# A change to a kernel

A Trainium2 kernel in Tile for eight cores. Each change is traced through the code before it is run; then its result is given, and at the end why.

## The inputs

From the reference program:

~~~python
D_MODEL = 1024
BATCH = 1
SEQ = 2048
DEPTH = 1
GLA_HEADS = 4
GLA_V_W = D_MODEL // 2
GLA_DV = GLA_V_W // GLA_HEADS
GLA_DK = GLA_DV // 2
GLA_QK_W = GLA_HEADS * GLA_DK
GLA_GATE_RANK = 16
GLA_LOGIT_NORM = 16.0
GLA_CHUNK = 64
RWKV_HEAD = 64
RWKV_W = D_MODEL // 2
RWKV_HEADS = RWKV_W // RWKV_HEAD
RWKV_DECAY_LORA = 64
RWKV_AAA_LORA = 64
RWKV_GATE_LORA = 128
RWKV_GN_EPS = RWKV_HEAD * 1e-5
GLA_SPLITS = (GLA_QK_W, GLA_QK_W, GLA_V_W, GLA_V_W, GLA_GATE_RANK, GLA_GATE_RANK)
RWKV_SPLITS = (RWKV_W, RWKV_W, RWKV_W, RWKV_DECAY_LORA, RWKV_AAA_LORA, RWKV_GATE_LORA)
GLA_PROJ_W = sum(GLA_SPLITS)
RWKV_PROJ_W = sum(RWKV_SPLITS)
GATE_PROJ_W = 2 * D_MODEL
N_PROJ = GLA_PROJ_W + RWKV_PROJ_W + GATE_PROJ_W
D_FF = ((8 * D_MODEL // 3) + 63) // 64 * 64
CONV_W = 3
NORM_EPS = 1e-6
HEAD_NORM_EPS = 1e-5
kernel_name = "bidir_gla_rwkv7_gated_hybrid"
~~~

The reference program's inputs, by name, type and shape, before any split over the cores:

~~~text
x: bfloat16 [1, 2048, 1024]
norm1_g: bfloat16 [1, 1024]
w_in: bfloat16 [1, 1024, 5408]
gla_wa2_f: bfloat16 [1, 16, 256]
gla_ba_f: bfloat16 [1, 256]
gla_wa2_b: bfloat16 [1, 16, 256]
gla_ba_b: bfloat16 [1, 256]
gla_norm_g: bfloat16 [1, 512]
gla_proj: bfloat16 [1, 512, 1024]
rwkv_mu_prev: bfloat16 [1, 1792]
rwkv_mu_next: bfloat16 [1, 1792]
rwkv_w0_f: bfloat16 [1, 512]
rwkv_w2_f: bfloat16 [1, 64, 512]
rwkv_w0_b: bfloat16 [1, 512]
rwkv_w2_b: bfloat16 [1, 64, 512]
rwkv_a0: bfloat16 [1, 512]
rwkv_a2: bfloat16 [1, 64, 512]
rwkv_g2: bfloat16 [1, 128, 512]
rwkv_k_k: bfloat16 [1, 512]
rwkv_k_a: bfloat16 [1, 512]
rwkv_r_k: bfloat16 [1, 8, 64]
rwkv_ln_w: bfloat16 [1, 512]
rwkv_ln_b: bfloat16 [1, 512]
rwkv_proj: bfloat16 [1, 512, 1024]
w_out: bfloat16 [1, 1024, 1024]
norm2_g: bfloat16 [1, 1024]
ffn_up: bfloat16 [1, 1024, 5504]
ffn_conv_w: bfloat16 [1, 3, 5504]
ffn_conv_b: bfloat16 [1, 5504]
ffn_down: bfloat16 [1, 2752, 1024]
norm_f_g: bfloat16 [1024]
~~~

## The kernel

This version passes the check below. Parts that the changes do not touch are left out, as marked.

~~~python
import numpy as np
import ml_dtypes
import concourse.bass as bass
from concourse import mybir
DBG = None
F32 = mybir.dt.float32
BF = mybir.dt.bfloat16
AF = mybir.ActivationFunctionType
OP = mybir.AluOpType
KAPPA = float(np.exp(-0.5))
DFF = 2752
LV = (2, 4, 8, 16, 32, 64)
NW = 6
def input_shard_spec():
    return {}
CW = {}
def _consts():
    i = np.arange(128)
    s, t = i[:, None], i[None, :]
    out = {"ident": s == t}
    same = s // 64 == t // 64
    out["bd1"] = same
    out["cen"] = (s == t) - same / 64.0
    out["ones"] = np.ones((128, 128))
    for d in (0, 1):
        lt = (s < t) if d == 0 else (s > t)
        le = (s <= t) if d == 0 else (s >= t)
        out["mA%d" % d] = np.concatenate([le, lt], 1)
        out["m1T%d" % d] = le & (s // 2 == t // 2)
        lv = []
        for m in LV:
            blk = (s // (2 * m) == t // (2 * m)) & (s // m != t // m)
            low = (s > t) if d == 0 else (s < t)
            lv.append((blk & low) | (s == t))
        out["lv%d" % d] = np.concatenate(lv, 1)
        out["mG%d" % d] = le & same
    off = 0
    arrs = []
    for k, v in out.items():
        CW[k] = (off, v.shape[1])
        off += v.shape[1]
        arrs.append(np.asarray(v, np.float32))
    return np.ascontiguousarray(np.concatenate(arrs, 1)).astype(ml_dtypes.bfloat16)
class Mem:
    def __init__(self, lo, hi):
        self.blk = [(lo, hi)]
        self.cur = lo
        self.used = 0
        self.peak = 0
    def get(self, n):
        n = (n + 31) // 32 * 32
        fit = [b for b in self.blk if b[1] - b[0] >= n]
        if not fit:
            return None
        if n >= 6000:
            lo, hi = fit[-1]
            st = hi - n
        else:
            nxt = [b for b in fit if b[0] >= self.cur] or fit
            lo, hi = nxt[0] if n <= 1100 else min(fit, key=lambda b: b[1] - b[0])
            st = lo
            if n <= 1100:
                self.cur = st + n
        self.blk.remove((lo, hi))
        if st > lo:
            self.blk.append((lo, st))
        if st + n < hi:
            self.blk.append((st + n, hi))
        self.blk.sort()
        self.used += n
        self.peak = max(self.peak, self.used)
        return st, n
    def put(self, off, n):
        self.used -= n
        self.blk.append((off, off + n))
        self.blk.sort()
        m = []
        for b in self.blk:
            if m and m[-1][1] == b[0]:
                m[-1] = (m[-1][0], b[1])
            else:
                m.append(b)
        self.blk = m
def kernel(tc, ins, outs):
    nc = tc.nc
    out = outs[0]
    V, A, G, PE, SP = nc.vector, nc.scalar, nc.gpsimd, nc.tensor, nc.sync
    pid = nc.partition_id()
# ... lines 89 to 91 left out
    def dbg(name, ap):
        if DBG is not None:
            dt_ = nc.dram_tensor("dbg_" + name, list(ap.shape), ap.dtype)
            SP.dma_start(out=dt_[tuple(slice(None) for _ in ap.shape)], in_=ap)
            DBG.append(name)
    from contextlib import ExitStack
    with ExitStack() as es:
        cst = es.enter_context(tc.sbuf_pool(name="cst", bufs=1))
        psp = es.enter_context(tc.psum_pool(name="psp", bufs=1))
        KC = cst.tile([128, cn.shape[1]], BF, name="KC")
        kdram = nc.inline_tensor(cn, name="kconst")
        def K(k):
            return KC[:, CW[k][0]:CW[k][0] + CW[k][1]]
        ident = K("ident")
        S1 = cst.tile([128, 128], BF, name="S1")
        w2 = cst.tile([64, 2, 512], BF, name="w2")
        a2 = cst.tile([128, 512], BF, name="a2")
        wa2 = cst.tile([32, 2, 256], BF, name="wa2")
        g2t = cst.tile([128, 512], BF, name="g2t")
        Pc = cst.tile([128, 92], F32, name="Pc")
        S1b = cst.tile([128, 128], BF, name="S1b")
        def sm(name, n, p=128, dt=F32):
            return cst.tile([p, n], dt, name=name)
# ... lines 115 to 126 left out
        em = sm("em", 2, 1)
        scl = cst.tile([128, 2, 2, 4], F32, name="scl")
        ssq = sm("ssq", 8)
        rkb = cst.tile([128, 4, 128], BF, name="rkb")
        vv = cst.tile([128, 2, 3, 4], F32, name="vv")
        hg = cst.tile([128, 4, 6], F32, name="hg")
        cw = cst.tile([128, 4, 44], F32, name="cw")
        hr = cst.tile([128, 10, 16], BF, name="hr")
        eg = cst.tile([128, 8, 2], BF, name="eg")
        TOT = 148 * 1024
        big = es.enter_context(tc.sbuf_pool(name="big", bufs=1))
        mem = Mem(0, TOT)
        wmem = Mem(TOT, TOT + NW * 4096)
        meta = {}
        cnt = [0]
        def al(name, shape, dt=BF):
            n = int(np.prod(shape[1:])) * (4 if dt == F32 else 2)
            g = mem.get(n)
            assert g is not None, ("sbuf", name, n, mem.used, mem.blk)
            cnt[0] += 1
            t = big.tile(list(shape), dt, name="%s_%d" % (name, cnt[0]), offset=g[0])
            meta[id(t)] = (t, g)
            return t
        def fr(*ts):
            for t in ts:
                _, g = meta.pop(id(t))
                (wmem if g[0] >= TOT else mem).put(*g)
        lowp = [False]
        def ps(shape=(128, 512), dt=F32):
            if lowp[0]:
                return psp.tile(list(shape), dt, name="pl", tag="pl", bufs=2)
            return psp.tile(list(shape), dt, name="ps", tag="ps", bufs=6)
        dcs = es.enter_context(ExitStack())
        dcp = dcs.enter_context(tc.sbuf_pool(name="dcp", bufs=1))
        def dc(name):
            return dcp.tile([128, 4, 128], BF, name=name, tag="dc", bufs=20)
        xo = al("xo", [128, 2, 1024])
        xh = al("xh", [1, 2, 1024])
        SP.dma_start(out=xo[:], in_=x[0, bass.ds(pid * 256, 256), :].rearrange("(n p) d -> p n d", p=128))
        A.dma_start(out=KC[:, 0:512], in_=kdram[:, 0:512])
        A.dma_start(out=xh[:, 0, :], in_=x[0, bass.ds((pid * 256 + 2047) % 2048, 1), :])
        A.dma_start(out=xh[:, 1, :], in_=x[0, bass.ds((pid * 256 + 256) % 2048, 1), :])
        edge = np.ones((8, 2), np.float32)
        edge[0, 0] = 0.0
        edge[7, 1] = 0.0
        A.dma_start(out=em[:], in_=nc.inline_tensor(edge, name="k_edge")[bass.ds(pid, 1), :])
        wq = []
        def wsrc(src, c0_, n):
            wq.append((lambda w_, s=src, c=c0_, m=n: SP.dma_start(out=w_[:, :, 0:m], in_=s[:, c:c + m].rearrange("(b p) c -> p b c", p=128)), [128, 8, 256]))
        def wrow(src, r0, nrow=256):
            def f(w_, s=src, r=r0, m=nrow):
                if m == 256:
                    SP.dma_start(out=w_[:], in_=s[r:r + 256, :].rearrange("(b p) c -> p b c", p=128))
                else:
                    SP.dma_start(out=w_[:, 0, :], in_=s[r:r + 128, :])
                    SP.dma_start(out=w_[0:m - 128, 1, :], in_=s[r + 128:r + m, :])
            wq.append((f, [128, 2, 1024]))
        for c in (3104, 2080, 2336, 1568, 1824, 2592, 2848):
            wsrc(w_in[0], c, 256)
        wsrc(w_in[0], 1536, 32)
        for c in (0, 256, 512, 768, 1024, 1280):
            wsrc(w_in[0], c, 256)
        for q in range(8):
            wsrc(w_in[0], 3360 + q * 256, 256)
        for nm in ("gla_proj", "rwkv_proj", "w_out"):
            for q in range(4 if nm == "w_out" else 2):
                wrow(ins[nm][0], q * 256)
        for q in range(11):
            for hf in (0, 1):
                wsrc(ins["ffn_up"][0], hf * DFF + q * 256, min(256, DFF - q * 256))
        for q in range(11):
            wrow(ins["ffn_down"][0], q * 256, 256 if q < 10 else 192)
        wl = []
        wi = [0]
        wcap = [NW]
        wlive = [0]
        def wfill():
            while len(wl) < len(wq) and wlive[0] < wcap[0]:
                f, shp = wq[len(wl)]
                g = wmem.get(4096) or (mem.get(4096) if wcap[0] > NW else None)
                if g is None:
                    break
                cnt[0] += 1
                t = big.tile(shp, BF, name="w%d" % len(wl), offset=g[0])
                meta[id(t)] = (t, g)
                f(t)
                wl.append(t)
                wlive[0] += 1
        def wnext():
            wfill()
            t = wl[wi[0]]
            wi[0] += 1
            return t
        def wdone(*ts):
            for t in ts:
                fr(t)
                wlive[0] -= 1
            wfill()
        wfill()
        SP.dma_start(out=KC[:, 512:], in_=kdram[:, 512:])
        gfb = al("gfb", [128, 1024])
        SP.dma_start(out=gfb[:], in_=ins["norm_f_g"][:].rearrange("(o c) -> o c", o=1).to_broadcast([128, 1024]))
        before = np.zeros((8, 8, 2, 2), np.float32)
        for i in range(8):
            before[i, :i, 0] = 1.0
            before[i, i + 1:, 1] = 1.0
        pm = cst.tile([128, 2, 8, 4], F32, name="pm")
        SP.dma_start(out=pm[:, 0].rearrange("p r k -> p (r k)"), in_=nc.inline_tensor(before.reshape(8, 32), name="k_before")[bass.ds(pid, 1), :].to_broadcast([128, 32]))
        G.memset(S1[:], 0.0)
        G.memset(S1b[:], 0.0)
        def prm(e, S, row, ap):
            e.dma_start(out=S[row:row + ap.shape[-1] // 128, :], in_=ap.rearrange("o (r c) -> (o r) c", c=128))
        for e, row, nm in ((G, 0, "norm1_g"), (G, 8, "rwkv_mu_prev"), (G, 22, "rwkv_mu_next"), (G, 36, "rwkv_w0_f"), (A, 40, "rwkv_w0_b"),
# ... lines 240 to 248 left out
        for row, nm in ((4, "rwkv_ln_w"), (8, "rwkv_ln_b"), (12, "gla_ba_f"), (14, "gla_ba_b"), (16, "norm2_g"), (32, "gla_norm_g")):
            prm(G, S1b, row, ins[nm][:, :])
        G.dma_start(out=S1b[0:4, :], in_=ins["rwkv_r_k"][0].rearrange("(r q) c -> r (q c)", q=2))
        S23 = []
        for i in range(2):
            St_ = cst.tile([88, 128], BF, name="S%d" % (2 + i))
# ... lines 255 to 266 left out
        V.tensor_scalar(out=pm[:, 1], in0=pm[:, 0], scalar1=-1.0, scalar2=1.0, op0=OP.mult, op1=OP.add)
        def pc(i, lo=0, hi=128):
            return Pc[lo:hi, i:i + 1]
        load = {"V": 0.0, "A": 0.0}
        def evac(o, i, n, scale=None, eng=None):
            tv, ta = 75 + n / 0.96, 75 + n / 1.2 + (80 if scale is not None else 0)
            if eng is None:
                eng = A if load["A"] + ta <= load["V"] + tv else V
            load["A" if eng is A else "V"] += ta if eng is A else tv
            if eng is A:
                A.activation(out=o, in_=i, func=AF.Copy, scale=1.0 if scale is None else scale)
            elif scale is None:
                V.tensor_copy(out=o, in_=i)
            else:
                V.tensor_scalar(out=o, in0=i, scalar1=scale, scalar2=None, op0=OP.mult)
        def dep(a, b):
            tc.add_manual_dep(a.ins, b.ins.name, mybir.DependencyInfo(mybir.DependencyClass.NoSync, mybir.DependencyReason.DATA), reason="act table")
        lastA = [None]
        def lnset(after=None):
            ld = A.preload_act_table_set("natural_log_exp_and_others")
            if after is not None:
                dep(ld, after)
            lastA[0] = ld
        def ln(**kw):
            i = A.activation(func=AF.Ln, **kw)
            if lastA[0] is not None:
                dep(i, lastA[0])
            return i
        lnset()
        def rms(sqs, n, name):
            pv = ps((128, n))
            for m in range(8):
                PE.matmul(pv[:], lhsT=K("ones"), rhs=sqs[:, m, :], start=m == 0, stop=m == 7)
            rs = al(name, [128, n], F32)
            ln(out=rs[:], in_=pv[:], scale=1.0 / 1024, bias=c_eps[:])
            A.activation(out=rs[:], in_=rs[:], func=AF.Exp, scale=-0.5)
            return rs
        so = al("so", [128, 4, 256])
        sgt = al("sgt", [128, 16, 256])
        xT = al("xT", [128, 8, 258])
        hT = al("hT", [128, 8, 258])
        for s in (0, 1):
            V.tensor_scalar(out=xh[:, s, :], in0=xh[:, s, :], scalar1=em[0:1, s:s + 1], scalar2=None, op0=OP.mult)
        sq = al("sq", [128, 8, 258])
        ph = ps((128, 16, 2), BF)
        for b in range(8):
            for s in (0, 1):
                PE.transpose(ph[:, b * 2 + s, 0:1], xh[0:1, s, b * 128:(b + 1) * 128], ident[0:1, 0:1])
        for s in (0, 1):
            V.tensor_copy(out=xT[:, :, 257 * s], in_=ph[:].rearrange("p (b s) o -> p b s o", s=2)[:, :, s, 0])
        for b4 in (0, 1):
            tp = ps((128, 4, 256), BF)
            for b in range(4):
                for n in (0, 1):
                    PE.transpose(tp[:, b, n * 128:(n + 1) * 128], xo[:, n, (b4 * 4 + b) * 128:(b4 * 4 + b + 1) * 128], ident)
            sl = slice(b4 * 4, b4 * 4 + 4)
            if b4 == 0:
                A.copy(out=xT[:, sl, 1:257], in_=tp[:])
                A.activation(out=sq[:, sl, :], in_=xT[:, sl, :], func=AF.Square)
            else:
                V.tensor_copy(out=xT[:, sl, 1:257], in_=tp[:])
                V.tensor_tensor(out=sq[:, sl, :], in0=xT[:, sl, :], in1=xT[:, sl, :], op=OP.mult)
        fr(xh)
        pp = ps((128, 92), BF)
        PE.transpose(pp[:, 0:56], S1[0:56, :], ident[0:56, 0:56])
        V.tensor_copy(out=Pc[:, 0:56], in_=pp[:, 0:56])
        rs1 = rms(sq, 258, "rs1")
        for b in range(8):
            V.scalar_tensor_tensor(out=hT[:, b, :], in0=xT[:, b, :], scalar=pc(b), in1=rs1[:], op0=OP.mult, op1=OP.mult)
        fr(sq, rs1, xT)
        V.tensor_tensor(out=c0[:], in0=Pc[:, 8:22], in1=Pc[:, 22:36], op=OP.add)
        V.tensor_scalar(out=c0[:], in0=c0[:], scalar1=-1.0, scalar2=1.0, op0=OP.mult, op1=OP.add)
        V.tensor_scalar(out=hw[:], in0=Pc[:, 36:48], scalar1=0.5, scalar2=None, op0=OP.mult)
        V.tensor_scalar(out=ka5[:], in0=Pc[:, 52:56], scalar1=0.5, scalar2=None, op0=OP.mult)
        V.tensor_scalar(out=ka1[:], in0=Pc[:, 52:56], scalar1=-0.5, scalar2=1.0, op0=OP.mult, op1=OP.add)
        def proj(w_, cc, n, lo, N):
            p = ps((128, N))
            for b in range(8):
                PE.matmul(p[0:n, :], lhsT=w_[:, b, cc:cc + n], rhs=hT[:, b, lo:lo + N], start=b == 0, stop=b == 7)
            return p
        def mix(p, ti, o):
            t_ = al("mt", [128, 256], F32)
            A.activation(out=t_[:], in_=p[:, 1:257], func=AF.Copy, scale=c0[:, ti:ti + 1])
            V.scalar_tensor_tensor(out=t_[:], in0=p[:, 0:256], scalar=pc(8 + ti), in1=t_[:], op0=OP.mult, op1=OP.add)
            V.scalar_tensor_tensor(out=o, in0=p[:, 2:258], scalar=pc(22 + ti), in1=t_[:], op0=OP.mult, op1=OP.add)
            fr(t_)
        sl_ = al("s_l", [128, 256])
        sg_ = al("s_g", [128, 256])
        w_ = wnext()
        mix(proj(w_, 0, 128, 0, 258), 12, sl_[:])
        mix(proj(w_, 128, 128, 0, 258), 13, sg_[:])
        wdone(w_)
        def proj4(name, t0):
            o = al(name, [128, 4, 256])
            for q in (0, 1):
                w_ = wnext()
                for m in (0, 1):
                    mix(proj(w_, m * 128, 128, 0, 258), t0 + q * 2 + m, o[:, q * 2 + m, :])
                wdone(w_)
            return o
        km = proj4("km", 4)
        A.activation(out=sl_[0:64, :], in_=sl_[0:64, :], func=AF.Tanh)
        A.activation(out=sg_[:], in_=sg_[:], func=AF.Tanh, scale=0.5)
        V.tensor_scalar(out=sg_[:], in0=sg_[:], scalar1=0.5, scalar2=0.5, op0=OP.mult, op1=OP.add)
# ... lines 371 to 391 left out
        def ch(t):
            return t.rearrange("p j (c t) -> p (j c) t", t=128)
        Gs_ = [None, None]
        cms = [None, None]
        for d in (0, 1):
# ... lines 397 to 402 left out
            E_ = V if d == 0 else G
# ... lines 404 to 410 left out
        V.tensor_tensor(out=sqk[:], in0=kkr[:], in1=kkr[:], op=OP.mult)
# ... lines 412 to 419 left out
        V.tensor_copy(out=Pc[:, 56:92], in_=pp2[:])
        V.tensor_scalar(out=gng[:], in0=Pc[:, 88:92], scalar1=0.5, scalar2=None, op0=OP.mult)
# ... lines 422 to 453 left out
        V.tensor_tensor(out=km[:], in0=tk_[:], in1=km[:], op=OP.mult)
        V.scalar_tensor_tensor(out=kkr[:], in0=kkr[:], scalar=-1.0, in1=inv[:], op0=OP.mult, op1=OP.mult)
        V.tensor_scalar(out=tk_[:], in0=tha[:], scalar1=-0.5, scalar2=-0.5, op0=OP.mult, op1=OP.add)
        V.tensor_tensor(out=tk_[:], in0=tk_[:], in1=kkr[:], op=OP.mult)
# ... lines 458 to 478 left out
        G.tensor_tensor(out=rkm[:], in0=rm[:], in1=km[:], op=OP.mult)
# ... lines 480 to 493 left out
        def totok(name, src):
            o = al(name, [128, 2, 4, 128])
            tp = ps((128, 2, 4, 128), BF)
            for c in (0, 1):
                for j in range(4):
                    PE.transpose(tp[:, c, j, :], src[:, j, c * 128:(c + 1) * 128], ident)
            evac(o[:], tp[:], 1024)
            return o
        rows_ = (slice(0, 64), slice(64, 128))
        Vt = totok("Vt", vm[:])
        fr(vm)
        Bt, Kt, At = [], [], []
        for d in (0, 1):
            At.append(totok("At", res[d][:, 1]))
        for d in (0, 1):
            Bt.append(totok("Bt", bbS[d][:]))
            Kt.append(totok("Kt", kbS[d][:]))
        fr(*bbS, *kbS)
        dgs = [al("dgs", [128, 2, 4, 128]) for _ in (0, 1)]
        for d in (0, 1):
            for c in (0, 1):
                G.tensor_tensor(out=dgs[d][:, c], in0=ident[:, None, :].to_broadcast([128, 4, 128]),
                                in1=scl[:, d, c, :].unsqueeze(2).to_broadcast([128, 4, 128]), op=OP.mult)
        Am = {}
        E, ET, U = {}, {}, {}
        for c in (0, 1):
            for d in (0, 1):
                for p in (0, 1):
                    rw = rows_[p]
                    am = al("Am", [128, 4, 4, 128])
                    for j in range(4):
                        pa = ps((128, 2, 256))
                        tk = slice(c * 128, (c + 1) * 128)
                        PE.matmul(pa[:, 0], lhsT=bb[d][rw, j, tk], rhs=res[d][rw, :, j, tk], start=True, stop=True)
                        PE.matmul(pa[:, 1], lhsT=kb[d][rw, j, tk], rhs=res[d][rw, :, j, tk], start=True, stop=True)
                        V.tensor_tensor(out=am[:, j, 0:2].rearrange("p a t -> p (a t)"), in0=pa[:, 0], in1=K("mA%d" % d), op=OP.mult)
                        load["V"] += 340
                        A.copy(out=am[:, j, 2:4].rearrange("p a t -> p (a t)"), in_=pa[:, 1])
                        load["A"] += 280
                    V.tensor_tensor(out=am[:, :, 1, :], in0=am[:, :, 1, :], in1=ident[:, None, :].to_broadcast([128, 4, 128]), op=OP.add)
                    et = dc("ET")
                    V.tensor_tensor(out=et[:], in0=am[:, :, 1, :], in1=K("m1T%d" % d)[:, None, :].to_broadcast([128, 4, 128]), op=OP.mult)
                    ET[d, p, c] = et
                    G.tensor_tensor(out=am[:, :, 2:4, :].rearrange("p j a t -> p j (a t)"), in0=am[:, :, 2:4, :].rearrange("p j a t -> p j (a t)"),
                                    in1=K("mA%d" % d)[:, None, :].to_broadcast([128, 4, 256]), op=OP.mult)
                    Am[d, p, c] = am
        rcv = al("rcv", [128, 8, 1024])
        bdT, nab = [], []
        for d in (0, 1):
            bd_ = al("bdT", [128, 2, 4, 128])
            bn_ = al("bdn", [128, 4, 128])
            G.memset(bd_[:], 0.0)
            G.memset(bn_[:], 0.0)
            bdT.append((bd_, bn_))
        lowp[0] = True
        with tc.high_priority(offset=-2500):
            afab = al("afab", [32, 256])
            w_ = wnext()
            pj = proj(w_, 0, 32, 1, 256)
            evac(afab[:], pj[0:32, :], 256)
            wdone(w_)
            gq = al("gq", [128, 2, 256])
            gk = al("gk", [128, 2, 256])
            for o, sc in ((gq, 0.125), (gk, None)):
                w_ = wnext()
                for m in (0, 1):
                    pj = proj(w_, m * 128, 128, 1, 256)
                    evac(o[:, m, :], pj[:], 256, scale=sc)
                wdone(w_)
            GVt = al("GVt", [128, 2, 512])
            wa_ = [wnext(), None]
            wa_[1] = wnext()
            for c in (0, 1):
                pg = ps((128, 2, 256))
                for hf in (0, 1):
                    for b in range(8):
                        PE.matmul(pg[:, hf, :], lhsT=hT[:, b, 1 + c * 128:129 + c * 128], rhs=wa_[hf][:, b, :], start=b == 0, stop=b == 7)
                evac(GVt[:, c, :], pg[:].rearrange("p h t -> p (h t)"), 512)
            wdone(*wa_)
            lz = al("lz", [128, 4, 256], F32)
            mnz = al("mnz", [128, 4, 256], F32)
# ... lines 575 to 634 left out
            GA = {}
# ... lines 636 to 652 left out
            for d in (0, 1):
# ... lines 654 to 662 left out
                def kv(cc, j):
                    return pk[cc % 2][:, j, cc // 2, :]
                for j in (0, 1):
# ... lines 666 to 668 left out
                    for i in range(3):
                        hs = hg[:, 2 * d + j, min(order[i], order[i + 1]):min(order[i], order[i + 1]) + 1]
                        A.activation(out=gL[:, d, i, j, :], in_=prev, func=AF.Copy, scale=hs)
                        M_ = al("M", [128, 128], F32)
# ... lines 673 to 706 left out
            for k in range(4):
                rr = range(0, 7) if k < 2 else range(7, 0, -1)
                for i, r in enumerate(rr):
                    kvr = grx[:, r, k * 128:(k + 1) * 128]
                    if i == 0:
# ... lines 712 to 716 left out
        with tc.high_priority(offset=-6000):
            for q in (0, 1):
                w_ = wnext()
                for m in (0, 1):
                    pj = proj(w_, m * 128, 128, 1, 256)
                    evac(so[:, q * 2 + m, :], pj[:], 256)
                wdone(w_)
            for q in range(8):
                w_ = wnext()
                for m in (0, 1):
                    pj = proj(w_, m * 128, 128, 1, 256)
                    evac(sgt[:, q * 2 + m, :], pj[:], 256)
                wdone(w_)
            tso = al("tso", [128, 4, 256])
            A.activation(out=tso[:], in_=so[:], func=AF.Tanh, scale=0.5)
# ... lines 732 to 736 left out
        bdx = {}
        for g in (0, 1):
            for d in (0, 1):
                t_ = al("bdx", [128, 3, 4, 128])
                G.memset(t_[rows_[0], :, :, rows_[1]], 0.0)
                G.memset(t_[rows_[1], :, :, rows_[0]], 0.0)
                bdx[d, g] = t_
        lowp[0] = False
        bts = [(d, p, c) for c in (0, 1) for d in (0, 1) for p in (0, 1)]
        for bt in bts:
            tp = ps((128, 4, 128), BF)
            for j in range(4):
                PE.transpose(tp[:, j, :], ET[bt][:, j, :], ident)
            e_ = dc("E")
            evac(e_[:], tp[:], 512)
            E[bt] = e_
        for grp in (bts[0:4], bts[4:8]):
            for li in range(6):
                for bt in grp:
                    d = bt[0]
                    pu = ps((128, 4, 128))
                    for j in range(4):
                        PE.matmul(pu[:, j, :], lhsT=Am[bt][:, j, 1, :], rhs=E[bt][:, j, :], start=True, stop=True)
                    u = dc("U")
                    lo = CW["lv%d" % d][0] + li * 128
                    V.tensor_tensor(out=u[:], in0=pu[:], in1=KC[:, None, lo:lo + 128].to_broadcast([128, 4, 128]), op=OP.mult)
                    load["V"] += 610
                    U[bt] = u
                for bt in grp:
                    pt = ps((128, 4, 128))
                    for j in range(4):
                        PE.matmul(pt[:, j, :], lhsT=U[bt][:, j, :], rhs=ET[bt][:, j, :], start=True, stop=True)
                    if li < 5:
                        pe_ = ps((128, 4, 128))
                        for j in range(4):
                            PE.matmul(pe_[:, j, :], lhsT=ET[bt][:, j, :], rhs=U[bt][:, j, :], start=True, stop=True)
                        en = dc("E")
                        evac(en[:], pe_[:], 512)
                        E[bt] = en
                    et = dc("ET")
                    evac(et[:], pt[:], 512)
                    ET[bt] = et
        Wt = {}
        for bt in bts:
            d, p, c = bt
            pk = ps((128, 4, 64))
            for j in range(4):
                PE.matmul(pk[:, j, :], lhsT=Am[bt][:, j, 3, :], rhs=Vt[:, c, j, rows_[p]], start=True, stop=True)
            kv_ = dc("akv")[:, :, 0:64]
            evac(kv_, pk[:], 256)
            pw = ps((128, 4, 2, 64))
            for j in range(4):
                PE.matmul(pw[:, j, 0, :], lhsT=ET[bt][:, j, :], rhs=At[d][:, c, j, rows_[p]], start=True, stop=True)
                PE.matmul(pw[:, j, 1, :], lhsT=ET[bt][:, j, :], rhs=kv_[:, j, :], start=True, stop=True)
            wt_ = al("Wt", [128, 4, 2, 64])
            evac(wt_[:], pw[:], 512)
            Wt[bt] = wt_
        fr(*At)
        dcs.close()
        post = es.enter_context(tc.sbuf_pool(name="post", bufs=1, reuse_waits="tile"))
        snd = post.tile([128, 1024], BF, name="snd")
        for d in (0, 1):
            a, b = d, 1 - d
            bd_, bn_ = bdT[d]
            pmT = ps((128, 2, 4, 64))
            pN = ps((128, 2, 4, 64))
            pMn = ps((128, 4, 64))
            for p in (0, 1):
                rw = rows_[p]
                for c in (b, a):
                    for j in range(4):
                        wt_ = Wt[d, p, c]
                        PE.matmul(pmT[rw, c, j, :], lhsT=ident[:, rw], rhs=dgs[d][:, c, j, rw], start=True, stop=False)
                        PE.matmul(pmT[rw, c, j, :], lhsT=wt_[:, j, 0, :], rhs=Bt[d][:, c, j, rw], start=False, stop=True)
                        PE.matmul(pN[rw, c, j, :], lhsT=Bt[d][:, c, j, rw], rhs=wt_[:, j, 1, :], start=True, stop=False)
                        PE.matmul(pN[rw, c, j, :], lhsT=Kt[d][:, c, j, rw], rhs=Vt[:, c, j, rw], start=False, stop=True)
                for j in range(4):
                    PE.matmul(pMn[rw, j, :], lhsT=ident[:, rw], rhs=dgs[d][:, a, j, rw], start=True, stop=False)
                    PE.matmul(pMn[rw, j, :], lhsT=Bt[d][:, a, j, rw], rhs=Wt[d, p, a][:, j, 0, :], start=False, stop=True)
            for p in (0, 1):
                rw = rows_[p]
                evac(bd_[rw, :, :, rw], pmT[rw], 512)
                evac(bn_[rw, :, rw], pMn[rw], 256)
            na_ = al("nab", [128, 2, 4, 64])
            evac(na_[:], pN[:], 512)
            pNc = ps((128, 4, 64))
            pMc = ps((128, 4, 128))
            for j in range(4):
                PE.matmul(pNc[:, j, :], lhsT=bd_[:, b, j, :], rhs=na_[:, a, j, :], start=True, stop=True)
                PE.matmul(pMc[:, j, :], lhsT=bn_[:, j, :], rhs=bd_[:, b, j, :], start=True, stop=True)
            for p in (0, 1):
                rw = rows_[p]
                V.tensor_tensor(out=snd[rw, d * 256:(d + 1) * 256].rearrange("p (j k) -> p j k", k=64), in0=pMc[rw, :, rw],
                                in1=vv[rw, d, d, :].unsqueeze(2).to_broadcast([64, 4, 64]), op=OP.mult)
            V.tensor_tensor(out=snd[:, 512 + d * 256:512 + (d + 1) * 256].rearrange("p (j k) -> p j k", k=64), in0=pNc[:], in1=na_[:, b], op=OP.add)
            fr(bn_)
            bdT[d] = bd_
            nab.append(na_)
        fr(*Bt, *Kt, *dgs)
        dbg("snd", snd[:])
        with tc.collective(replica_groups=[list(range(8))], shared_outs=[rcv[:]], sems=1) as cc:
            (recv,) = cc.sems
            inc = cc.remote_dma_broadcast_einops(rcv[:], snd[:], remote_sem=recv, repeat="R p f -> S p R f")
            cc.wait_inc(recv, inc, acquire=[rcv[:]])
        with tc.high_priority(offset=-600):
            lowp[0] = True
            oA = al("oA", [128, 4, 256])
            for c in (0, 1):
                po = ps((128, 4, 128))
                for h in range(4):
                    j, p = h // 2, h % 2
                    for e in (0, 1):
# ... lines 849 to 852 left out
                        for d in (0, 1):
                            ms.append((GVt[:, c, h * 128:(h + 1) * 128], GA[d, p][:, j * 2 + c, e * 64:e * 64 + 64]))
                            i = cc_ - 1 if d == 0 else 2 - cc_
                            if i >= 0:
                                ms.append((gL[:, d, i, j, :], qz[:, p, d, j, t64]))
                            ms.append((Gin[:, 2 * d + j, :], q2z[:, p, d, j, t64]))
                        for k, (l, r) in enumerate(ms):
                            PE.matmul(o, lhsT=l, rhs=r, start=k == 0, stop=k == len(ms) - 1)
                evac(oA[:, :, c * 128:(c + 1) * 128], po[:], 512)
            fr(qz, q2z, GVt, gL, Gin, *GA.values())
            dbg("oA", oA[:])
# ... lines 864 to 887 left out
        for d in (0, 1):
            qp_ = post.tile([128, 4, 2, 128], BF, name="Qp%d" % d)
# ... lines 890 to 921 left out
        Qall = [post.tile([128, 8, 4, 64], BF, name="Qall%d" % d) for d in (0, 1)]
# ... lines 923 to 935 left out
        for d in (0, 1):
# ... lines 937 to 940 left out
            qb_ = post.tile([128, 2, 4, 128], BF, name="Qbd%d" % d)
# ... lines 942 to 953 left out
        for c in (0, 1):
            py = ps((128, 4, 128))
            for p in (0, 1):
                rw = rows_[p]
                for j in range(4):
                    o = py[rw, j, :]
                    PE.matmul(o, lhsT=Qbd[0][:, c, j, rw], rhs=Qp[0][:, j, c, :], start=True, stop=False)
                    PE.matmul(o, lhsT=Qbd[1][:, c, j, rw], rhs=Qp[1][:, j, c, :], start=False, stop=True)
            cs = slice(c * 128, (c + 1) * 128)
            ysb = al("ysb", [128, 512])
# ... lines 964 to 979 left out
            fr(ysb, ysq, rs, yn)
        fr(bv, gg, Vt, *yi, *Wt.values(), *Am.values())
        mg = al("mg", [128, 8, 256])
        for m in range(8):
            pb = ps((128, 256))
            for j in range(4):
                PE.matmul(pb[:], lhsT=wpa[2 + j // 2][:, j % 2, m * 128:(m + 1) * 128], rhs=oB[:, j, :], start=j == 0, stop=j == 3)
            t2 = al("t2", [128, 256])
            V.scalar_tensor_tensor(out=t2[:], in0=sgt[:, 8 + m, :], scalar=1.0, in1=pb[:], op0=OP.add, op1=OP.mult)
            G.tensor_tensor(out=mg[:, m, :], in0=t1[:, m, :], in1=t2[:], op=OP.add)
            fr(t2)
        wdone(*wpa)
        fr(so, oB, sgt, t1)
        x2 = al("x2", [128, 2, 1024], F32)
        hh2 = al("hh2", [128, 8, 258])
        wpo = [wnext() for _ in range(4)]
        for n in (0, 1):
            for hf in (0, 1):
                po = ps((128, 512))
                for j in range(8):
                    PE.matmul(po[:], lhsT=mg[:, j, n * 128:(n + 1) * 128], rhs=wpo[j // 2][:, j % 2, hf * 512:(hf + 1) * 512], start=j == 0, stop=j == 7)
                cs = slice(hf * 512, (hf + 1) * 512)
                V.scalar_tensor_tensor(out=x2[:, n, cs], in0=po[:], scalar=0.5, in1=xo[:, n, cs], op0=OP.mult, op1=OP.add)
                jk = al("jk", [128, 512])
                A.activation(out=jk[:], in_=x2[:, n, cs], func=AF.Square, accum_out=ssq[:, 2 * n + hf:2 * n + hf + 1])
# ... lines 1005 to 1007 left out
            ln(out=rv[:], in_=ssq[:, 4 + n:5 + n], scale=1.0 / 1024, bias=c_eps[:])
            A.activation(out=rv[:], in_=rv[:], func=AF.Exp, scale=-0.5)
            hn = al("hn", [128, 1024])
            V.tensor_scalar(out=hn[:], in0=x2[:, n, :], scalar1=rv[:], scalar2=None, op0=OP.mult)
            tp = ps((128, 8, 128), BF)
            for b in range(8):
                PE.transpose(tp[:, b, :], hn[:, b * 128:(b + 1) * 128], ident)
            V.tensor_tensor(out=hh2[:, :, 1 + n * 128:129 + n * 128], in0=tp[:], in1=Pc[:, 72:80].unsqueeze(2).to_broadcast([128, 8, 128]), op=OP.mult)
            fr(hn, rv)
        wdone(*wpo)
        fr(mg, xo, hT)
        dbg("hh2a", hh2[:])
        G.memset(hr[:], 0.0)
        V.tensor_copy(out=eg[:, :, 0], in_=hh2[:, :, 1])
        V.tensor_copy(out=eg[:, :, 1], in_=hh2[:, :, 256])
        with tc.collective(replica_groups=[list(range(8))], shared_outs=[hr[:, 1:9, :]], sems=1) as cc:
            (recv,) = cc.sems
            inc = cc.remote_dma_broadcast_einops(hr[:, 1:9, :], eg[:].rearrange("p b s -> p (b s)"), remote_sem=recv, repeat="R p f -> S p R f")
            cc.wait_inc(recv, inc, acquire=[hr[:, 1:9, :]])
        V.tensor_copy(out=hh2[:, :, 0], in_=hr[:, bass.ds(pid, 1), :].rearrange("p o (b s) -> p (o b) s", s=2)[:, :, 1])
        V.tensor_copy(out=hh2[:, :, 257], in_=hr[:, bass.ds(pid + 2, 1), :].rearrange("p o (b s) -> p (o b) s", s=2)[:, :, 0])
        acts = al("acts", [128, 22, 256])
        wt = {}
        for m in range(22):
            n = 128 if m < 21 else 64
            q, mm = divmod(m, 2)
            if mm == 0:
                wt[0] = wnext()
                wt[1] = wnext()
            uc = []
            for hf in (0, 1):
                pu = ps((128, 258))
                for b in range(8):
                    PE.matmul(pu[0:n, :], lhsT=wt[hf][:, b, mm * 128:mm * 128 + n], rhs=hh2[:, b, :], start=b == 0, stop=b == 7)
                k = hf * 22 + m
                u1 = al("u%d" % hf, [128, 256], F32)
                A.activation(out=u1[0:n, :], in_=pu[0:n, 1:257], func=AF.Identity, scale=cw[0:n, 1, k:k + 1], bias=cw[0:n, 3, k:k + 1])
                V.scalar_tensor_tensor(out=u1[0:n, :], in0=pu[0:n, 0:256], scalar=cw[0:n, 0, k:k + 1], in1=u1[0:n, :], op0=OP.mult, op1=OP.add)
                V.scalar_tensor_tensor(out=u1[0:n, :], in0=pu[0:n, 2:258], scalar=cw[0:n, 2, k:k + 1], in1=u1[0:n, :], op0=OP.mult, op1=OP.add)
                uc.append(u1)
            sl2 = al("sl2", [128, 256])
            lastS = A.activation(out=sl2[0:n, :], in_=uc[0][0:n, :], func=AF.Silu)
            G.tensor_tensor(out=acts[0:n, m, :], in0=sl2[0:n, :], in1=uc[1][0:n, :], op=OP.mult)
            fr(sl2, *uc)
            if mm == 1 or m == 21:
                wcap[0] += 1 if q >= 2 else 0
                wdone(wt[0], wt[1])
        fr(hh2)
        wcap[0] = 40
# ... lines 1057 to 1091 left out
~~~

## The check

Each version is built for the chip and then run in the instruction-level simulator with its race detector on. The run must end, and the outputs must be finite and agree with the reference within bounds. A version can fail by a data race, a semaphore race, a deadlock, NaN or inf, wrong values, a read of memory that it has not written, or a refusal by the build. The simulator fills memory that was never written with NaN and refuses most reads of bytes that still belong to an earlier tile. Tile gives a tile its slot at its first write; tiles of one tag take their slots in the order in which the code first writes them, while other ready work may be reordered; a deadlock over slots is found when the kernel is built.

## Change 1, to the kernel above

~~~diff
--- before.py
+++ after.py
@@ -31,7 +31,9 @@
         for m in LV:
             blk = (s // (2 * m) == t // (2 * m)) & (s // m != t // m)
             low = (s > t) if d == 0 else (s < t)
-            lv.append((blk & low) | (s == t))
+            half = (i // m) % 2 == d
+            lv.append(((blk & low) | (s == t))[:, half])
+            lv.append((s == t)[:, ~half])
         out["lv%d" % d] = np.concatenate(lv, 1)
         out["mG%d" % d] = le & same
     off = 0
@@ -133,16 +135,19 @@
         cw = cst.tile([128, 4, 44], F32, name="cw")
         hr = cst.tile([128, 10, 16], BF, name="hr")
         eg = cst.tile([128, 8, 2], BF, name="eg")
-        TOT = 148 * 1024
+        TOT = 144 * 1024
         big = es.enter_context(tc.sbuf_pool(name="big", bufs=1))
-        mem = Mem(0, TOT)
+        LOW = 30 * 1024
+        mem = Mem(LOW, TOT)
+        lmem = Mem(0, LOW)
+        lowp = [False]
         wmem = Mem(TOT, TOT + NW * 4096)
         meta = {}
         cnt = [0]
         def al(name, shape, dt=BF):
             n = int(np.prod(shape[1:])) * (4 if dt == F32 else 2)
-            g = mem.get(n)
-            assert g is not None, ("sbuf", name, n, mem.used, mem.blk)
+            g = (lmem.get(n) or mem.get(n)) if lowp[0] else (mem.get(n) or lmem.get(n))
+            assert g is not None, ("sbuf", name, n, mem.used, mem.blk, lmem.used, lmem.blk)
             cnt[0] += 1
             t = big.tile(list(shape), dt, name="%s_%d" % (name, cnt[0]), offset=g[0])
             meta[id(t)] = (t, g)
@@ -150,8 +155,7 @@
         def fr(*ts):
             for t in ts:
                 _, g = meta.pop(id(t))
-                (wmem if g[0] >= TOT else mem).put(*g)
-        lowp = [False]
+                (wmem if g[0] >= TOT else mem if g[0] >= LOW else lmem).put(*g)
         def ps(shape=(128, 512), dt=F32):
             if lowp[0]:
                 return psp.tile(list(shape), dt, name="pl", tag="pl", bufs=2)
@@ -159,7 +163,7 @@
         dcs = es.enter_context(ExitStack())
         dcp = dcs.enter_context(tc.sbuf_pool(name="dcp", bufs=1))
         def dc(name):
-            return dcp.tile([128, 4, 128], BF, name=name, tag="dc", bufs=20)
+            return dcp.tile([128, 2, 4, 128], BF, name=name, tag=name, bufs=4)
         xo = al("xo", [128, 2, 1024])
         xh = al("xh", [1, 2, 1024])
         SP.dma_start(out=xo[:], in_=x[0, bass.ds(pid * 256, 256), :].rearrange("(n p) d -> p n d", p=128))
@@ -189,6 +193,8 @@
         for q in range(8):
             wsrc(w_in[0], 3360 + q * 256, 256)
         for nm in ("gla_proj", "rwkv_proj", "w_out"):
+            if nm == "w_out":
+                wq.append((lambda w_: SP.dma_start(out=w_[:], in_=x[0, bass.ds(pid * 256, 256), :].rearrange("(n p) d -> p n d", p=128)), [128, 2, 1024]))
             for q in range(4 if nm == "w_out" else 2):
                 wrow(ins[nm][0], q * 256)
         for q in range(11):
@@ -326,7 +332,7 @@
             else:
                 V.tensor_copy(out=xT[:, sl, 1:257], in_=tp[:])
                 V.tensor_tensor(out=sq[:, sl, :], in0=xT[:, sl, :], in1=xT[:, sl, :], op=OP.mult)
-        fr(xh)
+        fr(xh, xo)
         pp = ps((128, 92), BF)
         PE.transpose(pp[:, 0:56], S1[0:56, :], ident[0:56, 0:56])
         V.tensor_copy(out=Pc[:, 0:56], in_=pp[:, 0:56])
@@ -509,15 +515,12 @@
             Bt.append(totok("Bt", bbS[d][:]))
             Kt.append(totok("Kt", kbS[d][:]))
         fr(*bbS, *kbS)
-        dgs = [al("dgs", [128, 2, 4, 128]) for _ in (0, 1)]
-        for d in (0, 1):
-            for c in (0, 1):
-                G.tensor_tensor(out=dgs[d][:, c], in0=ident[:, None, :].to_broadcast([128, 4, 128]),
-                                in1=scl[:, d, c, :].unsqueeze(2).to_broadcast([128, 4, 128]), op=OP.mult)
         Am = {}
-        E, ET, U = {}, {}, {}
+        ET = {}
         for c in (0, 1):
             for d in (0, 1):
+                et = dc("ET")
+                ET[d, c] = et
                 for p in (0, 1):
                     rw = rows_[p]
                     am = al("Am", [128, 4, 4, 128])
@@ -531,9 +534,7 @@
                         A.copy(out=am[:, j, 2:4].rearrange("p a t -> p (a t)"), in_=pa[:, 1])
                         load["A"] += 280
                     V.tensor_tensor(out=am[:, :, 1, :], in0=am[:, :, 1, :], in1=ident[:, None, :].to_broadcast([128, 4, 128]), op=OP.add)
-                    et = dc("ET")
-                    V.tensor_tensor(out=et[:], in0=am[:, :, 1, :], in1=K("m1T%d" % d)[:, None, :].to_broadcast([128, 4, 128]), op=OP.mult)
-                    ET[d, p, c] = et
+                    V.tensor_tensor(out=et[:, p], in0=am[:, :, 1, :], in1=K("m1T%d" % d)[:, None, :].to_broadcast([128, 4, 128]), op=OP.mult)
                     G.tensor_tensor(out=am[:, :, 2:4, :].rearrange("p j a t -> p j (a t)"), in0=am[:, :, 2:4, :].rearrange("p j a t -> p j (a t)"),
                                     in1=K("mA%d" % d)[:, None, :].to_broadcast([128, 4, 256]), op=OP.mult)
                     Am[d, p, c] = am
@@ -743,58 +744,67 @@
                 bdx[d, g] = t_
         lowp[0] = False
         bts = [(d, p, c) for c in (0, 1) for d in (0, 1) for p in (0, 1)]
-        for bt in bts:
-            tp = ps((128, 4, 128), BF)
-            for j in range(4):
-                PE.transpose(tp[:, j, :], ET[bt][:, j, :], ident)
+        prs = [(d, c) for c in (0, 1) for d in (0, 1)]
+        E = {}
+        for pr in prs:
+            tp = ps((128, 8, 128), BF)
+            for k in range(8):
+                PE.transpose(tp[:, k, :], ET[pr][:, k // 4, k % 4, :], ident)
             e_ = dc("E")
-            evac(e_[:], tp[:], 512)
-            E[bt] = e_
-        for grp in (bts[0:4], bts[4:8]):
-            for li in range(6):
-                for bt in grp:
-                    d = bt[0]
-                    pu = ps((128, 4, 128))
-                    for j in range(4):
-                        PE.matmul(pu[:, j, :], lhsT=Am[bt][:, j, 1, :], rhs=E[bt][:, j, :], start=True, stop=True)
-                    u = dc("U")
-                    lo = CW["lv%d" % d][0] + li * 128
-                    V.tensor_tensor(out=u[:], in0=pu[:], in1=KC[:, None, lo:lo + 128].to_broadcast([128, 4, 128]), op=OP.mult)
-                    load["V"] += 610
-                    U[bt] = u
-                for bt in grp:
-                    pt = ps((128, 4, 128))
-                    for j in range(4):
-                        PE.matmul(pt[:, j, :], lhsT=U[bt][:, j, :], rhs=ET[bt][:, j, :], start=True, stop=True)
-                    if li < 5:
-                        pe_ = ps((128, 4, 128))
-                        for j in range(4):
-                            PE.matmul(pe_[:, j, :], lhsT=ET[bt][:, j, :], rhs=U[bt][:, j, :], start=True, stop=True)
-                        en = dc("E")
-                        evac(en[:], pe_[:], 512)
-                        E[bt] = en
-                    et = dc("ET")
-                    evac(et[:], pt[:], 512)
-                    ET[bt] = et
+            evac(e_[:].rearrange("q p j t -> q (p j) t"), tp[:], 1024)
+            E[pr] = e_
+        for li, m in enumerate(LV):
+            def half(ap, h):
+                return ap.rearrange("q (b h c) -> q b h c", h=2, c=m)[:, :, h, :]
+            def halves(t, h):
+                return t.rearrange("q p j (b h c) -> q (p j) b h c", h=2, c=m)[:, :, :, h, :]
+            for pr in prs:
+                d, c = pr
+                lo = CW["lv%d" % d][0] + li * 128
+                u = dc("U")
+                uh = u[:].rearrange("q p j (h t) -> q (p j) h t", h=2)
+                G.tensor_copy(out=uh[:, :, 1 - d, :], in_=KC[:, None, lo + 64:lo + 128].to_broadcast([128, 8, 64]))
+                pu = ps((128, 8, 64))
+                for k in range(8):
+                    p, j = k // 4, k % 4
+                    PE.matmul(pu[:, k, :], lhsT=Am[d, p, c][:, j, 1, :], rhs=half(E[pr][:, p, j, :], d), start=True, stop=True)
+                V.tensor_tensor(out=uh[:, :, d, :], in0=pu[:], in1=KC[:, None, lo:lo + 64].to_broadcast([128, 8, 64]), op=OP.mult)
+                load["V"] += 610
+                pt = ps((128, 8, 64))
+                for k in range(8):
+                    p, j = k // 4, k % 4
+                    ul = u[:, p, j, :].rearrange("q (h b c) -> q b h c", h=2, c=m)
+                    PE.matmul(pt[:, k, :], lhsT=ul, rhs=half(ET[pr][:, p, j, :], 1 - d), start=True, stop=True)
+                if li < 5:
+                    pe_ = ps((128, 8, 64))
+                    for k in range(8):
+                        p, j = k // 4, k % 4
+                        PE.matmul(pe_[:, k, :], lhsT=ET[pr][:, p, j, :], rhs=u[:, p, j, d * 64:d * 64 + 64], start=True, stop=True)
+                    evac(halves(E[pr][:], d), pe_[:].rearrange("q k (b c) -> q k b c", c=m), 512)
+                evac(halves(ET[pr][:], 1 - d), pt[:].rearrange("q k (b c) -> q k b c", c=m), 512)
+        dgs = [dc("E") for _ in (0, 1)]
+        for d in (0, 1):
+            for c in (0, 1):
+                G.tensor_tensor(out=dgs[d][:, c], in0=ident[:, None, :].to_broadcast([128, 4, 128]),
+                                in1=scl[:, d, c, :].unsqueeze(2).to_broadcast([128, 4, 128]), op=OP.mult)
         Wt = {}
-        for bt in bts:
-            d, p, c = bt
-            pk = ps((128, 4, 64))
-            for j in range(4):
-                PE.matmul(pk[:, j, :], lhsT=Am[bt][:, j, 3, :], rhs=Vt[:, c, j, rows_[p]], start=True, stop=True)
-            kv_ = dc("akv")[:, :, 0:64]
-            evac(kv_, pk[:], 256)
-            pw = ps((128, 4, 2, 64))
-            for j in range(4):
-                PE.matmul(pw[:, j, 0, :], lhsT=ET[bt][:, j, :], rhs=At[d][:, c, j, rows_[p]], start=True, stop=True)
-                PE.matmul(pw[:, j, 1, :], lhsT=ET[bt][:, j, :], rhs=kv_[:, j, :], start=True, stop=True)
-            wt_ = al("Wt", [128, 4, 2, 64])
-            evac(wt_[:], pw[:], 512)
-            Wt[bt] = wt_
+        for d, c in prs:
+            pk = ps((128, 8, 64))
+            for k in range(8):
+                p, j = k // 4, k % 4
+                PE.matmul(pk[:, k, :], lhsT=Am[d, p, c][:, j, 3, :], rhs=Vt[:, c, j, rows_[p]], start=True, stop=True)
+            kv_ = dc("U")[:].rearrange("q p j t -> q (p j t)")[:, 0:512].rearrange("q (k t) -> q k t", t=64)
+            evac(kv_, pk[:], 512)
+            for p in (0, 1):
+                pw = ps((128, 4, 2, 64))
+                for j in range(4):
+                    PE.matmul(pw[:, j, 0, :], lhsT=ET[d, c][:, p, j, :], rhs=At[d][:, c, j, rows_[p]], start=True, stop=True)
+                    PE.matmul(pw[:, j, 1, :], lhsT=ET[d, c][:, p, j, :], rhs=kv_[:, 4 * p + j, :], start=True, stop=True)
+                wt_ = al("Wt", [128, 4, 2, 64])
+                evac(wt_[:], pw[:], 512)
+                Wt[d, p, c] = wt_
         fr(*At)
-        dcs.close()
-        post = es.enter_context(tc.sbuf_pool(name="post", bufs=1, reuse_waits="tile"))
-        snd = post.tile([128, 1024], BF, name="snd")
+        snd = al("snd", [128, 1024])
         for d in (0, 1):
             a, b = d, 1 - d
             bd_, bn_ = bdT[d]
@@ -832,7 +842,9 @@
             fr(bn_)
             bdT[d] = bd_
             nab.append(na_)
-        fr(*Bt, *Kt, *dgs)
+        fr(*Bt, *Kt)
+        dcs.close()
+        post = es.enter_context(tc.sbuf_pool(name="post", bufs=1, reuse_waits="tile"))
         dbg("snd", snd[:])
         with tc.collective(replica_groups=[list(range(8))], shared_outs=[rcv[:]], sems=1) as cc:
             (recv,) = cc.sems
@@ -992,6 +1004,7 @@
         fr(so, oB, sgt, t1)
         x2 = al("x2", [128, 2, 1024], F32)
         hh2 = al("hh2", [128, 8, 258])
+        xo = wnext()
         wpo = [wnext() for _ in range(4)]
         for n in (0, 1):
             for hf in (0, 1):
@@ -1014,8 +1027,8 @@
                 PE.transpose(tp[:, b, :], hn[:, b * 128:(b + 1) * 128], ident)
             V.tensor_tensor(out=hh2[:, :, 1 + n * 128:129 + n * 128], in0=tp[:], in1=Pc[:, 72:80].unsqueeze(2).to_broadcast([128, 8, 128]), op=OP.mult)
             fr(hn, rv)
-        wdone(*wpo)
-        fr(mg, xo, hT)
+        wdone(xo, *wpo)
+        fr(mg, hT)
         dbg("hh2a", hh2[:])
         G.memset(hr[:], 0.0)
         V.tensor_copy(out=eg[:, :, 0], in_=hh2[:, :, 1])
~~~

### Trace

1. The hunks in order.
 - `_consts`: each level of `lv%d` now holds 64 selected columns, then 64 identity columns.
 - `TOT` becomes 144 KiB; `mem` covers 30–144 KiB and the new `lmem` covers 0–30 KiB. `al` and `fr` choose between them, and `lowp` moves up.
 - `dc` gives `[128, 2, 4, 128]` tiles, with tag = name and 4 buffers.
 - `wq` gains a reload of `xo` ahead of `w_out`; the first `xo` is freed early.
 - `dgs` moves after the solve and takes tag `E`.
 - `ET` becomes one tile per (d, c).
 - The solve is rewritten with half-width updates in place.
 - `kv_` takes tag `U`, `snd` comes from `al`, and `dcs.close()` and `post` move down.
 - `xo = wnext()`, and `wdone(xo, *wpo)` replaces the old free.

2. Mask width and order. Each level contributes 64 + 64 = 128 columns, six levels give 768, so `lo = CW[...] + li * 128` still lands. For d=0, m=2, `half` picks t = 0,1,4,5,...; `low` is s > t, so the off-diagonal entries of a 4-block have t in its first half: all are kept. For d=1, `low` is s < t, so t is in the second half, which is `(i // m) % 2 == 1`. The other 64 columns had only the diagonal. At m=64, d=0 takes t = 0..63. The mask loses nothing.

3. Is `u` the same matrix as before? `uh[:, :, d, :]` holds the product times the selected mask; `uh[:, :, 1 - d, :]` holds identity columns from `lo + 64`. Formerly those columns were the diagonal of `pu`, a product of unit triangular matrices, so 1. Column order in `u` is (h, b, c), and `ul` rearranges it to (b, h, c), the natural order: for m=2 the strides are 2, 64, 1 with counts 32, 2, 2, giving 128 weights; for m=64 they are 1, 2, 64. The h=d half matches `half(E, d)` in (b, c) order. Same matrix.

4. Do the unwritten halves stay right? `pe_` is ET^T U; where a U column is an identity column, the result is the old E column. So only half d changes, and `evac(halves(E[pr][:], d), ...)` writes that half. For `pt` = U^T ET, the extra term multiplies rows s of half 1-d. ET is block diagonal with m-blocks before the level, so those rows are nonzero only in columns of half 1-d. Exactly `halves(ET[pr][:], 1 - d)` is written. At li=5, m=64, d=0, columns 64..127 of ET are updated; E is no longer needed. The algebra closes.

5. In-place order. In one trip `pu` reads E, `pt` and `pe_` read ET, then E is written, then ET. Could the ET write overtake `pe_`'s read? Both accesses name the same tile, and the tracked write-after-read dependency puts a semaphore on it. The next level's `pu` reads E after its write by the same tracking. At each trip the sequence is identical.

6. Shapes and banks. `pu`, `pt`, `pe_` are 8*64*4 = 2048 bytes, one bank; `tp` of `(128, 8, 128)` bf16 is also 2048. Every matmul is a single start/stop group, and the Trainium skill's PSUM page says a first matmul clears bits, not data, so eight finished slices coexist. The moving operand is 64 columns. The evacuation operands are [128, 8, b, c], three free dimensions; (p j) merges because strides 512 and 128 with count 4 are contiguous. GpSimd touches only `u` and `KC`, both SBUF. Is the three-free-dimension stationary operand legal? Its partitions are dim 0 and the later dims are element steps, which fits the 4-D operand layout of the skill's SBUF page; a stricter builder check cannot be excluded from the code.

7. Tags. `ET`: four tiles, four slots, never re-requested; created before both p writes. `E`: four tiles, then two for `dgs`, which take slots 0 and 1 once E of the first two pairs is last read at li=5. The `dgs` writes stand later in the code than those reads, so no circular wait. `U`: 24 solve tiles plus 4 for `kv_`; trip 5 (li=1, first pair) reuses slot 0 after li=0's `pt` and `pe_`, which precede it. No user holds an old U across four requests. `kv_` reads only the first 512 elements, which `evac` wrote as [8, 64]; index `4 * p + j` matches k.

8. PSUM ring `ps`, six slots: trip order is pu, pt, pe_. `pt` waits for `u` only, `pe_` likewise, and both are drained in the same trip. At most three are needed at once, so no slot deadlock.

9. Moved `dgs`: it reads `scl` and `ident`, still live `cst` tiles; the writes are above the uses in the `pmT` and `pMn` matmuls. `dcs.close()` now follows those uses. The size per (d) is 2*4*128*2 = 2048, equal to a `dc` tile. `snd` is fully written: columns 0–511 by both p halves, 512–1023 for both d. It is never freed in printed lines, which costs space only and leaves its bytes alone until the broadcast reads them.

10. Space. `dc`: 20*1024 = 20 KiB becomes 3*4*2048 = 24 KiB; `big` shrinks by 4 KiB: net zero. Later, `post` loses the 2 KiB `snd` and gains the larger freed region. Within `al`, `xo` (4 KiB) and `dgs` (4 KiB) go, `snd` adds 2 KiB, capacity falls 4 KiB, and a boundary at 30 KiB is added; either side falls back to the other. The peak depends on omitted allocations, so fragmentation is an open risk, not a finding.

11. Allocation order: `get` returns a tuple, truthy even at offset 0, so `or` does not skip a block at 0. `fr` sorts by `TOT` and `LOW` consistently, and `mem.put` never merges across 30 KiB.

12. Weight stream. Are the consumers aligned? The queue reads gla 2, rwkv 2, xo, w_out 4, and the calls are `wpa` (its creation is omitted, four entries by use), then `xo`, then four `wpo`. With the cap at least 6: wpa 4 + xo + first w_out are loaded; `wdone(*wpa)` frees four, giving at least xo + 4 w_out + one ffn tile. All five `wnext` calls find a tile. `xo` is [128, 2, 1024] bf16 = 4096 bytes, and the reload is the same SP expression as the first load. `x` is not rebound in printed lines. The DMA writes it before the residual read, by tracked dependency.

13. Early free: the first `xo` is read by the transposes above `fr(xh, xo)`, so a tile at its offset must wait for them by the release. Printed lines show no other read before the reload.

14. Weighing: no certain fault was found. The riskiest new access is the in-place half write of ET, closed by the block-diagonal structure and the tracked reads before it. Remaining doubts are allocator fragmentation at build and acceptance of `ul` as weights. The forecast is that the version passes.

Verdict before the run: it passes the check (chance of passing: 77 in 100).

### Result

The version was refused by the build.

~~~text
AssertionError: matmul: the stationary operand (lhsT) lowers to [[1024, 128], [2, 32], [64, 2], [1, 2]], which must be a [K, M] pattern with exactly one free dimension (got 4 dims including the partition dim); slice or rearrange lhsT so its free dims merge (the compiler back end: "RHS AP can only have one free dimension")
~~~

## Trying a fix

The message prints the pattern of `ul` at the first level: 128 partitions with step 1024 (the row 2*4*128 of `u`), then b = 32 with step 2, h = 2 with step 64, c = 2 with step 1. Step 6 took the stationary operand for a 4-D one; the build allows it one free dimension. The change set this off by storing `u` as (h, b, c) and permuting it back in `lhsT=ul`. Columns of the stationary operand become rows of `pt`, so they must be natural order with one step. Storing `u` in natural order supplies that: both writers then use `halves`, and `pe_` picks its columns with `half` on the moving side, which already takes such patterns in `pu`. The other printed stationary slices have one free dimension.

~~~diff
--- before.py
+++ after.py
@@ -763,22 +763,21 @@
                 lo = CW["lv%d" % d][0] + li * 128
                 u = dc("U")
-                uh = u[:].rearrange("q p j (h t) -> q (p j) h t", h=2)
-                G.tensor_copy(out=uh[:, :, 1 - d, :], in_=KC[:, None, lo + 64:lo + 128].to_broadcast([128, 8, 64]))
+                G.tensor_copy(out=halves(u[:], 1 - d), in_=KC[:, lo + 64:lo + 128].rearrange("q (b c) -> q b c", c=m)[:, None, :, :].to_broadcast([128, 8, 64 // m, m]))
                 pu = ps((128, 8, 64))
                 for k in range(8):
                     p, j = k // 4, k % 4
                     PE.matmul(pu[:, k, :], lhsT=Am[d, p, c][:, j, 1, :], rhs=half(E[pr][:, p, j, :], d), start=True, stop=True)
-                V.tensor_tensor(out=uh[:, :, d, :], in0=pu[:], in1=KC[:, None, lo:lo + 64].to_broadcast([128, 8, 64]), op=OP.mult)
+                V.tensor_tensor(out=halves(u[:], d), in0=pu[:].rearrange("q k (b c) -> q k b c", c=m),
+                                in1=KC[:, lo:lo + 64].rearrange("q (b c) -> q b c", c=m)[:, None, :, :].to_broadcast([128, 8, 64 // m, m]), op=OP.mult)
                 load["V"] += 610
                 pt = ps((128, 8, 64))
                 for k in range(8):
                     p, j = k // 4, k % 4
-                    ul = u[:, p, j, :].rearrange("q (h b c) -> q b h c", h=2, c=m)
-                    PE.matmul(pt[:, k, :], lhsT=ul, rhs=half(ET[pr][:, p, j, :], 1 - d), start=True, stop=True)
+                    PE.matmul(pt[:, k, :], lhsT=u[:, p, j, :], rhs=half(ET[pr][:, p, j, :], 1 - d), start=True, stop=True)
                 if li < 5:
                     pe_ = ps((128, 8, 64))
                     for k in range(8):
                         p, j = k // 4, k % 4
-                        PE.matmul(pe_[:, k, :], lhsT=ET[pr][:, p, j, :], rhs=u[:, p, j, d * 64:d * 64 + 64], start=True, stop=True)
+                        PE.matmul(pe_[:, k, :], lhsT=ET[pr][:, p, j, :], rhs=half(u[:, p, j, :], d), start=True, stop=True)
                     evac(halves(E[pr][:], d), pe_[:].rearrange("q k (b c) -> q k b c", c=m), 512)
                 evac(halves(ET[pr][:], 1 - d), pt[:].rearrange("q k (b c) -> q k b c", c=m), 512)
~~~

`u[:, p, j, :]` is 128 elements at step 1, so `pt` meets the rule at every level, and each half of `u` keeps its values and writer. New are three logical free dimensions on the copy and the product; 8 * (64 // m) * m is 512 on every side. No tile or byte is added. The build stopped in the first solve trip, so later allocations such as `Wt` and `snd`, and the moved `xo`, were untested; space is the main doubt. Chance of passing: 75 in 100.

The patched version passed the check.

The run confirms that the build takes `lhsT=u[:, p, j, :]` and the three free dimensions on the copy and the product, and that the whole version, with its allocations and the reloaded `xo`, passes; the patched version was not run on a chip. The patch cures the fault. It gives up only the regrouped storage of `u`, and with it the contiguous 64-column writes and the contiguous read of `u` in `pe_`. No other printed place needs the same mend.

## Why change 1 failed

The rule comes from the build's message: the stationary operand must be a `[K, M]` pattern with "exactly one free dimension". Dims of count above 1 merge only where the outer step is the inner step times the inner count: at `m=2`, b would need 64 * 2 = 128 and h would need 1 * 2 = 2. Before the change, `U[bt][:, j, :]` was 128 adjacent columns in natural order.

On a chip. The build refuses this version, so no program exists and nothing reaches a chip.

The trace in hindsight. Step 6 went wrong. It asked the right question about `ul`, then let the operand through because its dims fit "the 4-D operand layout of the skill's SBUF page", adding that a stricter builder check "cannot be excluded". That layout bounds encodings in general; it does not say what the builder accepts as weights. Step 3 had already computed the steps and counts, and they cannot merge. Every stationary operand printed in the passing kernel, such as `Am[bt][:, j, 3, :]` or `U[bt][:, j, :]`, has one free dimension, so `ul` was the only new form; that should have raised it to the leading risk. Step 14 named `ul` among the remaining doubts, but ranked the in-place write of ET above it. The other doubt there, fragmentation at build, did not come true in the patched version.

Smaller slips: in step 3, "for m=64 they are 1, 2, 64" gives the counts, not the strides; the h and c strides there are 64 and 1, and because b has count 1, only at that last level does `ul` collapse to one dim. Step 5 says that the sequence is identical at each trip, but `if li < 5:` leaves out `pe_` and the write of E at the last level. Step 8 says that `pt` "waits for `u` only", but `pt` and `pe_` also read the ET written at the level before; that write stands earlier in the code, so the conclusion about slots holds.

To carry over. When a change moves a column permutation into the read of a matmul's `lhsT`, write out its steps and counts for each block size and check that the free dims merge into one at every size; fitting the general operand layout is not enough.
